# Transformer layer with sparse and differential attention and a gated feed-forward network

A Trainium2 kernel in Tile, and a series of changes to it. Each change is traced through the code, then its result is given.

The kernel computes one layer for 1024 tokens: projections, sparse attention (`nsa_units`) and differential attention (`diff_units`), an output projection with layer norm, then a gated feed-forward part and a second layer norm. Float32 operands are split into a high and a low part, and `mm3` adds three matmuls per product; the gate, up and down products use a seven-product block scheme. Attention runs in phases: each unit has a `front` and a later `back`, and `pump` inserts filler work such as projections for the coming phase. Attention results go to the DRAM tile `mix_d`, which `out_start` reads row by row. Slots are shared by tag, and the framework derives semaphores and slot waits from the order of reads and writes in the code.

## The inputs

The reference program's inputs, by name, type and shape:

~~~text
x: float32 [1, 1024, 1024]
w_in: float32 [1, 1024, 2840]
diff_lq1: float32 [1, 64]
diff_lk1: float32 [1, 64]
diff_lq2: float32 [1, 64]
diff_lk2: float32 [1, 64]
diff_subln_g: float32 [1, 128]
cmp_pe_k: float32 [1, 32, 64]
cmp_w1_k: float32 [1, 2048, 128]
cmp_w2_k: float32 [1, 128, 64]
cmp_pe_v: float32 [1, 32, 64]
cmp_w1_v: float32 [1, 2048, 128]
cmp_w2_v: float32 [1, 128, 64]
w_out: float32 [1, 1024, 1024]
ln1_g: float32 [1, 1024]
ln1_b: float32 [1, 1024]
w_gate: float32 [1, 1024, 2816]
w_up: float32 [1, 1024, 2816]
w_down: float32 [1, 2816, 1024]
ln2_g: float32 [1, 1024]
ln2_b: float32 [1, 1024]
~~~

## The kernel

This version passes the check below. Parts that the changes do not touch are left out, as marked.

~~~python
import math
from contextlib import ExitStack
import numpy as np
import concourse.bass as bass
import concourse.tile as tile
from concourse import mybir
from concourse.masks import make_identity
from concourse._compat import with_exitstack
F32 = mybir.dt.float32
F32R = mybir.dt.float32r
AF = mybir.ActivationFunctionType
ALU = mybir.AluOpType
AX = mybir.AxisListType
P = 128
T = 1024
DM = 1024
NB = T // P
KT = DM // P
DFF = 2816
NF = DFF // P
NCMP = 63
WIN_BLOCKS = 5
AHEAD = 1.25
BACK_LATER = 60
FILL_LATER = 2000
BIG = 1.0e30
ALPHA = float(np.float32(2.0 ** 0.25))
LAM_INIT = 0.8 - 0.6 * math.exp(-0.3 * 0)
SLOPES = [float(v) for v in (2.0 ** (-8.0 * (np.arange(12) + 1) / 12)).astype(np.float32)]
EPS = 1e-5
@with_exitstack
def layer_kernel(ctx: ExitStack, tc: tile.TileContext, xT, x, w_t, w_vg, w_dv, lam_in, subln,
                 pe, w1, w2, w_out, ln1, w_gate, w_up, w_down, ln2, out):
    nc = tc.nc
    const = ctx.enter_context(tc.tile_pool(name="const", bufs=1))
    big = ctx.enter_context(tc.tile_pool(name="big", bufs=8))
    slots = ctx.enter_context(tc.tile_pool(name="slots", bufs=1))
    psum = ctx.enter_context(tc.tile_pool(name="psum", bufs=1, space=bass.MemoryType.PSUM))
    dram = ctx.enter_context(tc.tile_pool(name="dram", bufs=1, space=bass.MemoryType.DRAM))
    def ps_s():
        return psum.tile([P, 512], F32, tag="S", name="psS", bufs=2)
    def ps_t():
        return psum.tile([P, 512], F32, tag="T", name="psT", bufs=3)
    def ps_o():
        return psum.tile([P, 512], F32, tag="O", name="psO", bufs=1)
    def ps_m():
        return psum.tile([P, 512], F32, tag="M", name="psM", bufs=2)
    def slot(n, dt=F32R):
        return slots.tile([P, 1024], dt, tag=f"slot{n}", name=f"slot{n}", bufs=1)
    def w_tile(dt=F32R):
        return slots.tile([P, 1024], dt, tag="w", name="w", bufs=5)
    mix_d = dram.tile([NB, P, KT, P], F32, name="mix_d")
    wo_d = dram.tile([2, 4, P, 1024], F32, name="wo_d")
    x1_d = dram.tile([NB, P, DM], F32, name="x1_d")
    a_d = dram.tile([NF // 2, 7, P, 512], F32, name="a_d")
    t_d = dram.tile([NF // 2, 7, P, 512], F32, name="t_d")
    def split(src, hi, lo, l_eng="dve"):
        nc.scalar.copy(hi, src)
        eng = nc.vector if l_eng == "dve" else nc.gpsimd
        eng.tensor_sub(lo, src, hi.bitcast(F32))
    def load_split(src, hi, lo, n=1024, l_eng="dve", land=None, pieces=1):
        raw = land or w_tile(F32)
        for k in range(pieces):
            cs = slice(k * n // pieces, (k + 1) * n // pieces)
            nc.sync.dma_start(raw[:, cs], src[:, cs])
            split(raw[:, cs], hi[:, cs], lo[:, cs], l_eng)
        return hi, lo
    def load_split_here(src, hi, lo, l_eng="dve", order=(0,)):
        n = 1024 // len(order)
        for k in order:
            raw = lo[:, k * n:(k + 1) * n].bitcast(F32)
            nc.sync.dma_start(raw, src[:, k * n:(k + 1) * n])
            split(raw, hi[:, k * n:(k + 1) * n], lo[:, k * n:(k + 1) * n], l_eng)
        return hi, lo
    def w_tiles():
        lo = w_tile()
        return w_tile(), lo
    def big_tile(dt=F32R):
        return big.tile([P, 2, 1024], dt, tag="big", name="big")
    def big_tiles():
        t = big_tile()
        return [t[:, 0, :], t[:, 1, :]]
    def mm3(acc, ah, al, bh, bl, first, last, more=False):
        nc.tensor.matmul(acc, lhsT=ah, rhs=bh, start=first, stop=False, skip_group_check=more)
        nc.tensor.matmul(acc, lhsT=ah, rhs=bl, start=False, stop=False, skip_group_check=more)
        nc.tensor.matmul(acc, lhsT=al, rhs=bh, start=False, stop=last, skip_group_check=more)
    ident = const.tile([P, P], F32, name="ident")
    make_identity(nc, ident)
    mhalf = const.tile([P, 8], F32, name="mhalf")
# ... lines 90 to 94 left out
    xs = {}
    def load_x(hf, kp, pieces=1):
        xs[hf, kp] = load_split(xT[hf, kp], *big_tiles(), land=slot((0, 1, 6, 7)[kp], F32), pieces=pieces)
    def x_at(k, t0, n):
# ... lines 99 to 101 left out
    with ExitStack() as ctx_a:
        pa = ctx_a.enter_context(tc.tile_pool(name="pa", bufs=1))
        def small(shape, tag, bufs, dt=F32):
            return pa.tile(shape, dt, tag=tag, name=tag, bufs=bufs)
# ... lines 106 to 112 left out
        def move(dst, src):
            nc.sync.dma_start(dst.bitcast(F32), src.bitcast(F32))
        def evac_k(out):
            def f(hf, ps):
                cs = slice(hf * 512, (hf + 1) * 512)
                for g in range(2):
                    own = slice(g * 64, g * 64 + 64)
                    other = slice(64 - g * 64, 128 - g * 64)
                    nc.scalar.copy(out[g][own, cs], ps[own])
                    nc.vector.tensor_sub(out[g][other, cs], ps[own], out[g][own, cs].bitcast(F32))
            return f
        def evac_q(q, scale, ps):
# ... lines 125 to 130 left out
        w2s = const.tile([P, 2, 64], F32, name="w2s")
        pes = const.tile([P, 2, 16], F32, name="pes")
        kcc = [const.tile([P, 64], F32R, name=f"kcc{g}") for g in range(2)]
        vcc = [const.tile([P, P], F32R, name=f"vcc{g}") for g in range(2)]
        def compress(c, A):
            blk = [slot(6 * c + 2 + n, F32) for n in range(2)]
            for jh in range(2):
                bv = blk[jh].rearrange("p (j g n) -> p j g n", j=8, g=2)
                nc.gpsimd.memset(bv[:, :, :, 63:64], 0.0)
                for g in range(2):
                    src = A[g].rearrange("p (n j s) -> p j n s", j=8, s=2)[:, :, :, 0]
                    lo = src[:, :, jh:jh + 63]
                    nc.gpsimd.tensor_add(bv[:, :, g, 0:63], lo,
                                         pes[:, c, jh * 8:(jh + 1) * 8].unsqueeze(2).to_broadcast([P, 8, 63]))
            w1s = []
            for jh in range(2):
                w = slot(6 * c + 4 + jh, F32)
                nc.sync.dma_start(w, w1[:, c, jh, :])
                w1s.append(w)
            hp = ps_m()
            for jh in range(2):
                for j in range(8):
                    nc.tensor.matmul(hp[:, :P], lhsT=w1s[jh][:, j * P:(j + 1) * P],
                                     rhs=blk[jh][:, j * P:(j + 1) * P],
                                     start=(jh == 0 and j == 0), stop=(jh == 1 and j == 7))
            xg = small([P, P], "tmp", 3)
            sg = small([P, P], "ms", 2)
# ... lines 158 to 180 left out
        def evac_c(A):
            def f(hf, ps):
                for g in range(2):
                    src = ps[g * 64:g * 64 + 64]
                    c0 = hf * 512
                    nc.scalar.copy(A[g][0:64, c0:c0 + 512], src)
                    if hf == 0:
                        nc.vector.tensor_copy(A[g][64:128, 0:511], src[:, 1:512])
                    else:
                        nc.vector.tensor_copy(A[g][64:128, 511:1023], src)
            return f
        dsel = pa.tile([P, 1024], F32, tag="dsel", name="dsel", bufs=1)
        dwin = pa.tile([P, 640], F32, tag="dwin", name="dwin", bufs=1)
        qscale = pa.tile([P, 12], F32, tag="qscale", name="qscale", bufs=1)
        valid = pa.tile([P, 8], F32, tag="valid", name="valid", bufs=1)
        lam = pa.tile([P, 4], F32, tag="lam", name="lam", bufs=1)
        g08 = pa.tile([P, 1], F32, tag="g08", name="g08", bufs=1)
        gates = pa.tile([P, 8, 24], F32, tag="gates", name="gates", bufs=1)
        def masks():
            nc.gpsimd.iota(dsel, pattern=[[-1, 1024]], base=896, channel_multiplier=1,
                           allow_small_or_imprecise_dtypes=True)
            nc.gpsimd.affine_select(dsel, dsel, pattern=[[-1, 1024]], base=896, channel_multiplier=1,
                                    compare_op=ALU.is_ge, fill=BIG)
            nc.gpsimd.iota(dwin, pattern=[[-1, 640]], base=512, channel_multiplier=1,
                           allow_small_or_imprecise_dtypes=True)
            nc.gpsimd.affine_select(dwin, dwin, pattern=[[-1, 640]], base=512, channel_multiplier=1,
                                    compare_op=ALU.is_ge, fill=BIG)
            nc.gpsimd.affine_select(dwin, dwin, pattern=[[1, 640]], base=-1, channel_multiplier=-1,
                                    compare_op=ALU.is_ge, fill=BIG)
            for n in range(12):
                heads = (4 + 2 * n, 5 + 2 * n) if n < 4 else (n // 2 - 2, n // 2 - 2)
                for a in range(2):
                    nc.gpsimd.memset(qscale[a * 64:(a + 1) * 64, n:n + 1], -1.0 / (8.0 * SLOPES[heads[a]]))
            nc.gpsimd.memset(valid, 1.0)
            nc.gpsimd.affine_select(valid, valid, pattern=[[128, 8]], base=-31, channel_multiplier=1,
                                    compare_op=ALU.is_ge, fill=0.0)
            lv = small([P, 256], "tmp", 3).rearrange("p (n d) -> p n d", n=4)
            nc.sync.dma_start(lv, lam_in.unsqueeze(0).to_broadcast([P, 4, 64]))
            pr = small([P, P], "ms", 2).rearrange("p (n d) -> p n d", n=2)
            nc.vector.tensor_mul(pr[:, 0, :], lv[:, 0, :], lv[:, 1, :])
            nc.vector.tensor_mul(pr[:, 1, :], lv[:, 2, :], lv[:, 3, :])
            nc.vector.reduce_sum(lam[:, 0:2], pr, axis=AX.X)
            nc.scalar.activation(lam[:, 2:4], lam[:, 0:2], AF.Exp)
            nc.vector.tensor_sub(lam[:, 0:1], lam[:, 3:4], lam[:, 2:3])
            nc.vector.tensor_scalar(lam[:, 0:1], lam[:, 0:1], -LAM_INIT, None, op0=ALU.add)
            nc.sync.dma_start(g08, subln)
            nc.vector.tensor_scalar(g08, g08, 1.0 - LAM_INIT, None, op0=ALU.mult)
# ... lines 228 to 231 left out
        def scores(q, k, k0, width, dist, slope, m, t):
            n = (width + 511) // 512
            w = width // n
            for h in range(n):
# ... lines 236 to 239 left out
                if h == 0 and n == 2:
                    m0 = pa.tile([P, 1], F32, tag="m0", name="m0", bufs=4)
# ... lines 242 to 245 left out
        def t_tiles(width):
            if width <= 512:
                t = pa.tile([P, 1024], F32, tag="t", name="t", bufs=6)
                return [t[:, 0:512], t[:, 512:1024]]
            return [pa.tile([P, 1024], F32, tag="t", name="t", bufs=6) for _ in range(2)]
        def exps(t, width, m, r):
            nc.scalar.activation(t[:, :width], t[:, :width], AF.Exp, bias=m, scale=-1.0, accum_out=r)
        def pt_tile():
            return pa.tile([P, 1024], F32R, tag="pt", name="pt", bufs=3)
# ... lines 255 to 266 left out
        def nsa_units(p, qt, K, V):
# ... lines 268 to 271 left out
            def cmp_front(hf):
                pc = pa.tile([P, 2, 4, 64], F32, tag="pc", name="pc", bufs=2)
# ... lines 274 to 293 left out
                state[hf] = pc
            def make(i, kind):
                nb = i + 1 if kind == 0 else min(i + 1, WIN_BLOCKS)
                j0 = i + 1 - nb
# ... lines 298 to 314 left out
                def back(fill):
                    if kind == 0:
                        state["po"] = po = ps_o()
                        ptc = transposed([state[i // 4][:, a, i % 4, :] for a in range(2)], rows=64)
                        nc.tensor.matmul(po[:, :256], lhsT=vcc[g], rhs=ptc[:, 0, :256], start=True, stop=False)
                    po = state["po"]
                    for jj in range(0, nb, 2):
                        js = range(jj, min(jj + 2, nb))
                        pt = transposed([ts[a][:, j * P:(j + 1) * P] for j in js for a in range(2)])
                        for n, j in enumerate(js):
                            v = V[kind][:, (j0 + j) * P:(j0 + j + 1) * P]
                            last = kind == 1 and j == nb - 1
                            nc.tensor.matmul(po[:, :256], lhsT=v, rhs=pt[:, 0, n * 256:(n + 1) * 256],
                                             start=False, stop=False)
                            nc.tensor.matmul(po[:, :256], lhsT=v, rhs=pt[:, 1, n * 256:(n + 1) * 256],
                                             start=False, stop=last)
                        fill((jj + len(js)) / nb)
                    if kind == 1:
                        tmp = small([P, 256], "tmp", 3)[0:64, :]
                        nc.scalar.copy(tmp, po[64:128, :256])
                        nc.vector.tensor_add(tmp, po[0:64, :256], tmp)
                        for a in range(2):
                            nc.sync.dma_start(mix_d[i, a * 64:(a + 1) * 64, 4 + p, :], tmp[:, a * P:(a + 1) * P])
# ... lines 338 to 340 left out
        def diff_units(h, qt, kd, V):
            slope = SLOPES[h]
            state = {}
            def make(i):
                hf, i4 = divmod(i, 4)
                width = (i + 1) * P
# ... lines 347 to 363 left out
                def back(fill):
                    if i4 == 0:
                        state["orow"] = small([P, 4, P], "od", 2)
                        state["ss"] = small([P, 4], "ss", 2)
                    orow, ss = state["orow"], state["ss"]
                    po = ps_o()
                    for j4 in range(0, i + 1, 4):
                        js = range(j4, min(j4 + 4, i + 1))
                        pt = transposed([ts[0][:, j * P:(j + 1) * P] for j in js])
                        for n, j in enumerate(js):
                            v = V[j // 2][:, (j % 2) * 512 + (h % 2) * 256:(j % 2) * 512 + (h % 2 + 1) * 256]
                            nc.tensor.matmul(po[:, :256], lhsT=pt[:, 0, n * P:(n + 1) * P], rhs=v,
                                             start=(j == 0), stop=False)
                            nc.tensor.matmul(po[:, :256], lhsT=pt[:, 1, n * P:(n + 1) * P], rhs=v,
                                             start=False, stop=(j == i))
                        fill((j4 + len(js)) / (i + 1))
                    tmp = small([P, P], "ms", 2)
                    nc.scalar.copy(tmp, po[:, 128:256])
                    nc.vector.tensor_add(orow[:, i4, :], po[:, 0:128], tmp)
                    nc.scalar.activation(tmp, orow[:, i4, :], AF.Square, accum_out=ss[:, i4:i4 + 1])
                    if i4 == 3:
                        late.append(lambda: finish(orow, ss, state["r0", hf]))
# ... lines 386 to 402 left out
        def proj_steps(w, hf, done):
# ... lines 404 to 408 left out
            done(hf, ps)
        def k_fill(n, where, out, halves=(0, 1)):
            def steps():
                if 0 in halves:
                    out.extend([slot(m) for m in where])
                    out.append(load_split(w_t[n], *w_tiles(), l_eng="pool", pieces=2))
                for hf in halves:
                    yield from proj_steps(out[2], hf, evac_k(out))
            return steps, 5.2 * len(halves)
        def q_tile():
            return pa.tile([P, 1024], F32R, tag="q", name="q", bufs=4)
        def q_fill(n, hf, qt, tiles=w_tiles):
            def steps():
                if hf == 0:
                    qt.append(load_split(w_t[n], *tiles(), l_eng="pool", pieces=2))
                w = qt[0]
                def done(_, ps):
                    q = [q_tile() for _ in range(2)]
                    evac_q(q, qscale[:, n - 4:n - 3], ps)
                    qt.append(q)
                yield from proj_steps(w, hf, done)
            return steps, 5.2
        def dv_fill(pair, where, out, blocks):
            def steps():
                parts = [(*load_split(w_dv[pair, :, kk, :], *w_tiles(), l_eng="pool", pieces=2), 4 * kk, 4) for kk in range(2)]
                for i in blocks:
                    if i % 2 == 0:
                        out.append(slot(where[i // 2]))
                    ps = ps_m()
                    yield from proj_rows(parts, 256, i, ps)
                    dst = out[i // 2][:, (i % 2) * 512:(i % 2 + 1) * 512].rearrange("p (h s e) -> p h s e", h=2, s=2)
                    split(ps[:, :256].rearrange("p (h e) -> p h e", h=2), dst[:, :, 0, :], dst[:, :, 1, :])
            return steps, 2.61 * len(blocks)
        acc, wo, lnp = [None] * NB, {}, []
        def wo_copy(nh):
            def steps():
                for kp in range(KT // 2):
                    nc.sync.dma_start(wo_d[nh, kp], w_out[nh, kp])
                    yield 0.0
            return steps, 0.0
        def wo_fill(nh):
            def steps():
                for kp in range(KT // 2):
                    wo[nh, kp] = load_split_here(wo_d[nh, kp], *big_tiles(), l_eng="pool", order=(0, 1))
                yield 0.0
            return steps, 0.0
        mix_rows = {}
        def out_start(i):
            acc[i] = slot((8, 9, 10, 11, 4, 2, 3, 5)[i], F32)
            nc.sync.dma_start(acc[i], x[i * P:(i + 1) * P, :])
            mix_rows[i] = load_split_here(mix_d[i].rearrange("p k t -> p (k t)"), *w_tiles(),
                                           "dve" if i < 4 else "pool", order=(1, 0))
        def out_half(i, nh, ps):
            m = mix_rows[i]
            cs = slice(nh * 512, (nh + 1) * 512)
            for k in (4, 5, 6, 7, 0, 1, 2, 3):
                ks = slice(k * P, (k + 1) * P)
                ws = slice((k % 2) * 512, (k % 2 + 1) * 512)
                w = wo[nh, k // 2]
                mm3(ps, m[0][:, ks], m[1][:, ks], w[0][:, ws], w[1][:, ws], k == 4, k == 3)
                yield 0.65
            nc.vector.scalar_tensor_tensor(acc[i][:, cs], acc[i][:, cs], ALPHA, ps, op0=ALU.mult, op1=ALU.add)
        def norm1(i, **kw):
            layer_norm(acc[i], **kw)
            nc.sync.dma_start(x1_d[i], acc[i])
        def out_fill(i, normed):
            def steps():
                out_start(i)
                for nh in range(2):
                    yield from out_half(i, nh, ps_m())
                if normed:
                    norm1(i)
            return steps, 10.4
        def norm_params(src):
            lnp[:] = [slot(0, F32), slot(1, F32)]
            for n in range(2):
                nc.sync.dma_start(lnp[n], src[n].unsqueeze(0).to_broadcast([P, DM]))
        def layer_norm(y, store=None, vector_only=False, st=None):
            if st is None:
                st = norm_stats(y, None, 1)
            norm_stats(y, st, 0)
            mv = const.tile([P, 4], F32, tag="mv", name="mv", bufs=2)
            nc.vector.bn_aggr(mv[:, 0:2], st)
            rsqrt(mv[:, 2:3], mv[:, 1:2], 1.0)
            if vector_only:
                for hf in range(2):
                    cs = slice(hf * 512, (hf + 1) * 512)
                    nc.vector.scalar_tensor_tensor(y[:, cs], y[:, cs], mv[:, 0:1], lnp[0][:, cs],
                                                   op0=ALU.subtract, op1=ALU.mult)
                    nc.vector.scalar_tensor_tensor(y[:, cs], y[:, cs], mv[:, 2:3], lnp[1][:, cs],
                                                   op0=ALU.mult, op1=ALU.add)
                    if store is not None:
                        nc.sync.dma_start(store[:, cs], y[:, cs])
                return
            nc.vector.tensor_scalar(mv[:, 3:4], mv[:, 0:1], mv[:, 2:3], -1.0, op0=ALU.mult, op1=ALU.mult)
            nc.scalar.activation(y, y, AF.Identity, bias=mv[:, 3:4], scale=mv[:, 2:3])
            nc.gpsimd.tensor_mul(y, y, lnp[0])
            nc.vector.tensor_add(y, y, lnp[1])
            if store is not None:
                nc.sync.dma_start(store, y)
        def norm_stats(y, st, hf):
            if st is None:
                st = const.tile([P, 2, 6], F32, tag="st", name="st", bufs=4)
            nc.vector.bn_stats(st[:, hf, :], y[:, hf * 512:(hf + 1) * 512])
            return st
        def ln_fill(rows):
            def steps():
                norm_params(ln1)
                for i in rows:
                    norm1(i)
                yield 0.0
            return steps, 0.0
        def t_tile(dt=F32R):
            return pa.tile([P, 1024], dt, tag="t", name="t", bufs=6)
        warm = ps_o()
        for _ in range(8):
            nc.tensor.matmul(warm[:, :P], lhsT=ident, rhs=ident, start=True, stop=True)
        xs[0, 0], raw_x = big_tiles(), slot(0, F32)
        w3, raw_w = [w_tiles()], w_tile(F32)
        for k in range(2):
            cs = slice(k * 512, (k + 1) * 512)
            nc.sync.dma_start(raw_x[:, cs], xT[0, 0][:, cs])
            nc.sync.dma_start(raw_w[:, cs], w_t[0][:, cs])
            for raw, t in ((raw_x, xs[0, 0]), (raw_w, w3[0])):
                split(raw[:, cs], t[0][:, cs], t[1][:, cs])
        w3.append(load_split(w_t[1], *w_tiles(), land=slot(8, F32), l_eng="pool", pieces=2))
        w3.append(load_split(w_t[2], t_tile(), t_tile(), land=slot(9, F32), l_eng="pool", pieces=2))
        for hf in range(2):
            for kp in range(KT // 2):
                if hf or kp:
                    load_x(hf, kp)
        nc.sync.dma_start(w2s, w2)
        nc.sync.dma_start(pes, pe)
        masks()
        A = [[t_tile(F32) for _ in range(2)] for _ in range(2)]
        K = [[slot(0), slot(1)], []]
        evacs = (evac_c(A[0]), evac_c(A[1]), evac_k(K[0]))
        for hf in range(2):
            ps3 = [f() for f in (ps_s, ps_m, ps_t)]
            for k in range(KT):
                ks = slice(k * P, (k + 1) * P)
                for n in range(3):
                    mm3(ps3[n], w3[n][0][:, ks], w3[n][1][:, ks], *x_at(k, hf * 512, 512), k == 0, k == KT - 1)
            for n in range(3):
                evacs[n](hf, ps3[n])
# ... lines 554 to 557 left out
        first_q = q_fill(4, 0, qn[0], lambda: [q_tile(), q_tile()])[0]()
        next(first_q)
        parts = []
        for k0, nk in ((0, 3), (3, 3), (6, 2)):
            n = nk * 280
            hi, lo = (t_tile(), t_tile()) if k0 else (pt_tile(), pt_tile())
            load_split(w_vg[:, k0 * 280:k0 * 280 + n], hi, lo, n)
            parts.append((hi, lo, k0, nk))
        for _ in first_q:
            pass
        gelu = [compress(c, A[c]) for c in range(2)]
        V = [[slot(n) for n in sl] for sl in ((2, 3), (4, 5))]
# ... lines 570 to 583 left out
        for h in range(8):
            nc.vector.tensor_mul(gates[:, :, 3 * h], gates[:, :, 3 * h], valid)
        def nsa(p):
            return lambda: nsa_units(p, qn[p], K[p // 2], [V[0][p // 2], V[1][p // 2]])
        made = {}
        def diff(h, first=0, last=NB):
            def f():
                if h not in made:
                    made[h] = diff_units(h, qd[h], kd[h], vd[h // 2])
                return made[h][first:last]
            return f
        def qf(p, hf):
            return q_fill(4 + p, hf, qn[p])
        def kf(hf):
            return k_fill(3, (6, 7), K[1], (hf,))
        def qdf(h, hf, tiles=w_tiles):
            return q_fill(8 + 2 * h, hf, qd[h], tiles)
        def kdf(h, hf):
            return k_fill(9 + 2 * h, ((0, 1), (2, 4))[h % 2], kd[h], (hf,))
        def dvf(pair, blocks):
            return dv_fill(pair, ((8, 9, 10, 11), (6, 7, 3, 5))[pair], vd[pair], blocks)
        held = []
        def finish_held():
            while held:
                held.pop(0)()
        def held_fill():
            def steps():
                tc.cur_priority -= FILL_LATER
                finish_held()
                tc.cur_priority += FILL_LATER
                yield 0.0
            return steps, 0.0
        phases = [
            (nsa(0), [qf(0, 1), kf(0), qf(1, 0), kf(1)], 1, 0, 1),
            (nsa(1), [qf(1, 1), dvf(0, range(8)), wo_copy(0), qf(2, 0)], 1, 0, 1),
            (nsa(2), [qf(2, 1), kdf(0, 0), wo_copy(1), qf(3, 0), kdf(0, 1)], 1, 0, 1),
            (nsa(3), [qf(3, 1), kdf(1, 0), qdf(0, 0), kdf(1, 1)], 1, 0, 1),
            (diff(0), [qdf(0, 1), dvf(1, range(4)), qdf(1, 0)], 1, 0, 1),
            (diff(1), [qdf(1, 1), dvf(1, range(4, 8)), kdf(2, 0), kdf(2, 1), qdf(2, 0)], 1, 0, 1),
            (diff(2, 0, 4), [kdf(3, 0), kdf(3, 1), qdf(3, 0)], 0, 0, 2),
            (diff(3, 0, 4), [qdf(2, 1)], 0, 0, 2),
            (diff(2, 4), [wo_fill(0), qdf(3, 1), wo_fill(1), held_fill(), out_fill(0, False), out_fill(1, False)], 0, 0, 2),
            (diff(3, 4), [ln_fill((0, 1)), out_fill(2, True), out_fill(3, True)], 0, 0, 2),
        ]
        pending = []
        def finish_unit(pump):
            held.extend(late)
            late.clear()
            if pending:
                back, base, size = pending.pop(0)
                tc.cur_priority += BACK_LATER
                back(lambda part: pump and pump(base + part * size))
                tc.cur_priority -= BACK_LATER
            finish_held()
        for make, fillers, due, after, look in phases:
            units = make()
            total = sum(u[2] for u in units[:-1])
            due_cost = sum(f[1] for f in fillers[:due])
            rate = sum(f[1] for f in fillers) / total if after == 0 else sum(f[1] for f in fillers[due:]) / (total - after)
            queue = [f[0] for f in fillers]
            run = {"gen": None, "spent": 0.0, "closed": 0}
            def pump(at, first=0):
                if after:
                    goal = due_cost * min(1.0, at / after) + max(0.0, at - after) * rate
                else:
                    goal = at * rate * AHEAD
                while run["spent"] < goal or run["closed"] < first:
                    if run["gen"] is None:
                        if not queue:
                            return
                        run["gen"] = queue.pop(0)()
                    tc.cur_priority += FILL_LATER
                    c = next(run["gen"], None)
                    tc.cur_priority -= FILL_LATER
                    if c is None:
                        run["gen"] = None
                        run["closed"] += 1
                    else:
                        run["spent"] += c
            at = 0.0
            for n, (front, back, cost) in enumerate(units):
                if n == len(units) // 2:
                    pump(0, due)
                front()
                pending.append((back, at, cost))
                while len(pending) > look:
                    finish_unit(pump)
                at += cost
            pump(1e9, 99)
            pending = [(p[0], 0.0, 0.0) for p in pending]
        while pending or late:
            finish_unit(None)
    pb = ctx.enter_context(tc.tile_pool(name="pb", bufs=1, reuse_waits="tile"))
    LO, HI = slice(0, 512), slice(512, 1024)
    def x_tile(name):
        return [pb.tile([P, 4, 512], F32R, tag=name, name=name)]
    def x_big():
        return [big_tile().rearrange("p a (b n) -> p (a b) n", n=512)]
    def x_slots(n):
        return [w_tile().rearrange("p (k n) -> p k n", n=512) for _ in range(n)]
    X = {n: (x_tile(f"x{n}h"), x_tile(f"x{n}l")) for n in ("11", "21")}
    def x_put(name, i, rows):
        tp = ps_t()
        for k in range(4):
            nc.tensor.transpose(tp[:, k * P:(k + 1) * P], rows[:, k * P:(k + 1) * P], ident)
        src = tp.rearrange("p (k t) -> p k t", t=P)
        h, l = X[name]
        n = 4 // len(h)
        cs = slice((i % 4) * P, (i % 4 + 1) * P)
        for j in range(len(h)):
            split(src[:, j * n:(j + 1) * n], h[j][:, :, cs], l[j][:, :, cs])
    def half_tile(n):
        return pb.tile([P, 512], F32, tag=f"half{n}", name=f"half{n}")
    def x_sums(i):
        b11, b21 = acc[i - 4][:, LO], acc[i - 4][:, HI]
        b12, b22 = acc[i][:, LO], acc[i][:, HI]
        t3, t2 = half_tile(2 * (i % 2)), half_tile(2 * (i % 2) + 1)
        nc.vector.tensor_sub(b11, b12, b11)
        nc.vector.tensor_sub(t3, b22, b12)
        x_put("T3", i, t3)
        nc.vector.tensor_sub(t2, b22, b11)
        x_put("T2", i, t2)
        nc.gpsimd.tensor_sub(b21, b21, t2)
    def out_half_now(i, nh, ps):
        for _ in out_half(i, nh, ps):
            pass
    for i in (4, 5):
        out_start(i)
    for i in range(4):
        x_put("11", i, acc[i][:, LO])
        x_put("21", i, acc[i][:, HI])
        if i == 2:
            for nh in range(2):
                out_half_now(4, nh, ps_s())
            norm1(4)
    for n in ("T3", "T2"):
        X[n] = (x_tile(f"x{n}h"), x_tile(f"x{n}l"))
    for nh in range(2):
        out_half_now(5, nh, ps_m())
    x_sums(4)
    norm1(5)
    for i in (6, 7):
        out_start(i)
        out_half_now(i, 0, ps_s())
    x_sums(5)
    X["22"] = (x_big(), x_big())
    out_half_now(6, 1, ps_m())
    norm1(6)
    for i in (4, 5):
        x_put("22", i, acc[i][:, HI])
    out_half_now(7, 1, ps_m())
    x_sums(6)
    norm1(7, vector_only=True)
    x_put("22", 6, acc[6][:, HI])
    turns = {"banks": 0, "gate": 0}
    def banks():
        turns["banks"] += 1
        return [ps_s(), ps_s(), ps_m(), ps_m()] if turns["banks"] % 2 else [ps_o(), ps_t(), ps_t(), ps_t()]
    def product(bank, op, name, more=False):
        for k in range(4):
            n = 4 // len(X[name][0])
            bh, bl = (t[k // n][:, k % n, :] for t in X[name])
            ks = slice(k * P, (k + 1) * P)
            mm3(bank, op[0][:, ks], op[1][:, ks], bh, bl, not more and k == 0, k == 3, more)
    def one_op(n, src):
        t = slot(n)
        split(src, t[:, LO], t[:, HI])
        return t[:, LO], t[:, HI]
    def two_ops(raw):
        t = big_tiles()
        split(raw, *t)
        return [[v[:, part] for v in t] for part in (LO, HI)]
    def gate_up(u, w, f, sa):
        raw1, raw2 = slot((6, 7)[u % 2], F32), slot(0, F32) if u % 2 else w_tile(F32)
        nc.sync.dma_start(raw1, w[f])
        nc.sync.dma_start(raw2, w[f + 1])
# ... lines 760 to 793 left out
    def down_weights(p):
        f1, f2 = slot(11, F32), slot(9, F32)
        nc.sync.dma_start(f1, w_down[2 * p])
        nc.sync.dma_start(f2, w_down[2 * p + 1])
        for n, t in ((0, f1[:, LO]), (1, f2[:, LO]), (2, f2[:, HI])):
            nc.sync.dma_start(t_d[p, n], t)
        nc.vector.tensor_sub(f1[:, HI], f2[:, HI], f1[:, HI])
        nc.vector.tensor_add(f1[:, LO], f1[:, HI], f1[:, LO])
        nc.vector.tensor_sub(f2[:, HI], f2[:, HI], f1[:, LO])
        nc.vector.tensor_sub(f2[:, LO], f2[:, LO], f1[:, LO])
        for n, t in ((1, f2[:, HI]), (2, f1[:, LO]), (3, f1[:, HI]), (4, f2[:, LO])):
            nc.sync.dma_start(t_d[p, 2 + n], t)
    def hidden_operands(p, g):
        a11, a21, a12, a22 = g[0][:, LO], g[0][:, HI], g[1][:, LO], g[1][:, HI]
        q0, q1 = slot(10, F32), slot(11, F32)
        nc.sync.dma_start(a_d[p, 0], a11)
        nc.sync.dma_start(a_d[p, 1], a12)
        nc.sync.dma_start(a_d[p, 2], a22)
        nc.vector.tensor_sub(a21, a11, a21)
        nc.vector.tensor_sub(q0[:, LO], a22, a21)
        nc.vector.tensor_add(q0[:, HI], q0[:, LO], a11)
        nc.vector.tensor_sub(q1[:, LO], a12, q0[:, LO])
        for n, t in ((3, a21), (2, q0[:, LO]), (1, q0[:, HI]), (4, q1[:, LO])):
            nc.sync.dma_start(a_d[p, 2 + n], t)
    for p in range(NF // 2):
        f = 2 * p
        g = [gate_tile() for _ in range(2)]
        gate, up = gate_up(f, w_gate, f, half_tile(0)), gate_up(f + 1, w_up, f, half_tile(1))
        next(gate)
        if p == 0:
            x_sums(7)
            X["T1"] = (x_big(), x_big())
            next(up)
        next(gate)
        if p == 0:
            for i in range(4, 8):
                x_put("T1", i, acc[i - 4][:, LO])
            x_put("22", 7, acc[7][:, HI])
            X["T4"] = (x_slots(2), x_slots(2))
            for i in range(4):
                x_put("T4", i, acc[i][:, HI])
        for t, cs in zip(g, next(gate)):
            for c, part in zip(cs, (LO, HI)):
                nc.scalar.activation(t[:, part], c, AF.Silu)
        if p > 0:
            next(up)
            down_weights(p - 1)
        next(up)
        cu = next(up)
        for n in range(2):
            for c, part in zip(cu[n], (LO, HI)):
                eng = nc.vector if (n, part) == (0, LO) else nc.gpsimd
                eng.tensor_mul(g[n][:, part], c, g[n][:, part])
        hidden_operands(p, g)
    down_weights(NF // 2 - 1)
    A_AT = {1: 0, 2: 1, 4: 2, 5: 3, 6: 4, 7: 5, 3: 6}
    B_AT = {1: 0, 2: 1, 3: 2, 5: 3, 6: 4, 7: 5, 4: 6}
    n_step = [0]
    X_TAGS = ["x11h", "x11l", "x21h", "x21l", "xT3h", "xT3l", "xT2h", "xT2l"]
    PLACES = X_TAGS[:6] + ["big"] * 4 + X_TAGS[6:] + ["big"] * 4
    def place():
        n_step[0] += 1
        return PLACES[(n_step[0] - 1) % len(PLACES)]
    def down_operand(n, p, where):
        op = big_tile() if where == "big" else pb.tile([P, 2, 1024], F32R, tag=where, name="op")
        raw = op[:, 1, :].bitcast(F32)
        nc.sync.dma_start(raw[:, LO], a_d[p, A_AT[n]])
        nc.sync.dma_start(raw[:, HI], t_d[p, B_AT[n]])
        split(raw, op[:, 0, :], op[:, 1, :])
        return op
    def mm_down(bank, op, j, first, last, more):
        js = slice(j * P, (j + 1) * P)
        mm3(bank, op[:, 0, js], op[:, 1, js], op[:, 0, HI], op[:, 1, HI], first, last, more)
    NP = NF // 2
    def down(n, bs, more=False):
        for p in range(NP):
            op = down_operand(n, p, place())
            for j in range(4):
                mm_down(bs[j], op, j, not more and p == 0, p == NP - 1, more)
    def halves(*n):
        return [t[:, part] for t in [slot(k, F32) for k in n] for part in (LO, HI)]
    def residual(i, t):
        acc[i] = t
        nc.sync.dma_start(t, x1_d[i])
    def add_to(i, part, src):
        dst = acc[i][:, part]
        nc.vector.scalar_tensor_tensor(dst, dst, ALPHA, src, op0=ALU.mult, op1=ALU.add)
    us, ws = halves(5, 9), halves(10, 11)
    bs = banks()
    down(1, bs)
    for j in range(4):
        nc.scalar.copy(us[j], bs[j])
        residual(j, slot((2, 4, 3, 6)[j], F32))
    down(2, bs, True)
    for j in range(4):
        add_to(j, LO, bs[j])
    bs = banks()
    down(6, bs)
    for j in range(4):
        nc.vector.tensor_add(us[j], bs[j], us[j])
        residual(j + 4, w_tile(F32))
    norm_params(ln2)
    bs = banks()
    down(5, bs)
    for j in range(4):
        nc.vector.tensor_add(ws[j], bs[j], us[j])
    down(3, bs, True)
    for j in range(4):
        add_to(j, HI, bs[j])
        nc.gpsimd.tensor_add(acc[j][:, HI], acc[j][:, HI], us[j])
        layer_norm(acc[j], out[j * P:(j + 1) * P, :])
    bs = banks()
    ops = []
    for p in range(NP):
        op = down_operand(7, p, X_TAGS[p % 8])
        for j in range(4):
            mm_down(bs[j], op, j, p == 0, p == NP - 1, False)
        ops.append(down_operand(4, p, "big" if p < 8 else X_TAGS[p - 5]))
    st = []
    for j in range(4):
        add_to(j + 4, HI, bs[j])
        nc.vector.tensor_add(acc[j + 4][:, HI], acc[j + 4][:, HI], ws[j])
        add_to(j + 4, LO, bs[j])
        nc.vector.tensor_add(acc[j + 4][:, LO], acc[j + 4][:, LO], us[j])
        st.append(norm_stats(acc[j + 4], None, 1))
    bs = banks()
    for j in range(4):
        for p, op in enumerate(ops):
            mm_down(bs[j], op, j, p == 0, p == NP - 1, False)
        dst = acc[j + 4][:, LO]
        nc.vector.tensor_add(dst, dst, bs[j])
        layer_norm(acc[j + 4], out[(j + 4) * P:(j + 5) * P, :], vector_only=True, st=st[j])
def _cols(w, start, n):
    return w[:, start:start + n].reshape(KT, P, n).transpose(1, 0, 2)
def _layout(inputs):
    a = {k: np.asarray(v) for k, v in inputs.items()}
    x = a["x"][0]
    w = a["w_in"][0]
    OFF_DQ, OFF_DK, OFF_DV, OFF_NQ = 0, 512, 1024, 1536
    OFF_CK, OFF_CV, OFF_SK, OFF_SV, OFF_WK, OFF_WV, OFF_G = 2048, 2176, 2304, 2432, 2560, 2688, 2816
    starts = [OFF_NQ + P * n for n in range(4)]
    for h in range(4):
        starts += [OFF_DQ + P * h, OFF_DK + P * h]
    cols = [_cols(w, s, P) for s in (OFF_CK, OFF_CV)]
    cols += [np.concatenate([_cols(w, s + 64 * g, 64) for s in (OFF_SK, OFF_WK)], axis=2) for g in range(2)]
    cols += [_cols(w, s, P) for s in starts]
    w_t = np.stack([c.reshape(P, KT * P) for c in cols])
    w_vg = np.concatenate([_cols(w, OFF_SV, P), _cols(w, OFF_WV, P), _cols(w, OFF_G, 24)], axis=2)
    w_dv = np.stack([_cols(w, OFF_DV + 256 * n, 256).reshape(P, 2, 1024) for n in range(2)])
    pe = np.stack([a["cmp_pe_" + c][0].reshape(16, P).T for c in "kv"], axis=1)
    w1 = np.stack([a["cmp_w1_" + c][0].reshape(2, 8, P, P).transpose(2, 0, 1, 3).reshape(P, 2, 1024)
                   for c in "kv"], axis=1)
    w2 = np.stack([a["cmp_w2_" + c][0] for c in "kv"], axis=1)
    tiles = lambda m: m.reshape(KT, P, NF, P).transpose(2, 1, 0, 3).reshape(NF, P, KT * P)
    return {
        "xT": x.T.reshape(4, 2, P, 2, 512).transpose(3, 0, 2, 1, 4).reshape(2, 4, P, 1024),
        "x": x,
        "w_t": w_t,
        "w_vg": w_vg.reshape(P, KT * 280),
        "w_dv": w_dv,
        "lam": np.stack([a["diff_" + n][0] for n in ("lq1", "lk1", "lq2", "lk2")]),
        "subln": a["diff_subln_g"][0].reshape(P, 1),
        "pe": pe,
        "w1": w1,
        "w2": w2,
        "w_out": a["w_out"][0].reshape(4, 2, P, 2, 512).transpose(3, 0, 2, 1, 4).reshape(2, 4, P, 1024),
        "ln1": np.stack([a["ln1_g"][0], a["ln1_b"][0]]),
        "w_gate": tiles(a["w_gate"][0]),
        "w_up": tiles(a["w_up"][0]),
        "w_down": a["w_down"][0].reshape(NF, P, DM),
        "ln2": np.stack([a["ln2_g"][0], a["ln2_b"][0]]),
    }
def kernel(**inputs):
# ... lines 967 to 970 left out
    for name, a in _layout(inputs).items():
        a = np.ascontiguousarray(a)
        arrays[f"in_{name}_dram"] = a
        args.append(nc.dram_tensor(f"in_{name}_dram", a.shape, mybir.dt.from_np(a.dtype), kind="ExternalInput").ap())
    args.append(nc.dram_tensor("out_0_dram", (T, DM), F32, kind="ExternalOutput").ap())
# ... lines 976 to 980 left out
~~~

## The check

Each version is built for the chip and then run in the instruction-level simulator with its race detector on. The run must end, and the outputs must be finite and agree with the reference within bounds. A version can fail by a data race (a PSUM bank conflict among them), a semaphore race, a deadlock, NaN or inf, wrong values, a read of memory that it has not written, or a refusal by the build. The simulator fills memory that was never written with NaN and refuses most reads of bytes that still belong to an earlier tile. Tile gives a tile its slot at its first write; tiles of one tag take their slots in the order in which the code first writes them, while other ready work may be reordered; a deadlock over slots is found when the kernel is built.

## Change 1, to the kernel above

~~~diff
--- before.py
+++ after.py
@@ -140,7 +140,7 @@
                 for g in range(2):
                     src = A[g].rearrange("p (n j s) -> p j n s", j=8, s=2)[:, :, :, 0]
                     lo = src[:, :, jh:jh + 63]
-                    nc.gpsimd.tensor_add(bv[:, :, g, 0:63], lo,
+                    nc.vector.tensor_add(bv[:, :, g, 0:63], lo,
                                          pes[:, c, jh * 8:(jh + 1) * 8].unsqueeze(2).to_broadcast([P, 8, 63]))
             w1s = []
             for jh in range(2):
@@ -456,8 +456,7 @@
         def out_start(i):
             acc[i] = slot((8, 9, 10, 11, 4, 2, 3, 5)[i], F32)
             nc.sync.dma_start(acc[i], x[i * P:(i + 1) * P, :])
-            mix_rows[i] = load_split_here(mix_d[i].rearrange("p k t -> p (k t)"), *w_tiles(),
-                                           "dve" if i < 4 else "pool", order=(1, 0))
+            mix_rows[i] = load_split_here(mix_d[i].rearrange("p k t -> p (k t)"), *w_tiles(), order=(1, 0))
         def out_half(i, nh, ps):
             m = mix_rows[i]
             cs = slice(nh * 512, (nh + 1) * 512)
~~~

The change moves the position-encoding add in `compress` from `nc.gpsimd` to `nc.vector`, and makes the split in `out_start` subtract on the vector engine for every row. Two things are to be checked: whether the add into `bv` is ordered against the memset of `bv` and the matmuls reading `blk`, and whether the in-place subtract on `lo` in `load_split_here` runs only after `hi` is copied.

Each `blk[jh]` has 1024 columns, viewed as 8 × 2 × 64. The gpsimd `memset` writes column 63 of every group, 16 columns. The two vector adds write 0 to 62, which is 2 × 8 × 63 = 1008. The writes are disjoint and cover all 1024 columns, and the eight slices `blk[jh][:, j * P:(j + 1) * P]` read exactly these. The matmuls follow in the code, so their tracked read dependency waits for both engines. The highest column that `lo` reads is 63 × 16 + 14 = 1022, which `evac_c` writes on both partition halves. The block is complete when it is read.

In `load_split_here`, `raw` is `lo` viewed as F32. `split` first issues `nc.scalar.copy(hi, src)`, and the subtract takes `hi` as an input, so it waits for that copy; a finished copy has also finished reading `src`. The subtract's source and destination addresses are equal, and the Trainium skill, "VectorE: DVE Perf Modes", gives `tensor_tensor` no two-port mode, so one stream replaces each element in place. Both 512-column pieces come out right.

Verdict: it passes the check.

Result: the version passed the check.

## Change 2, on top of change 1

~~~diff
--- before.py
+++ after.py
@@ -21,6 +21,7 @@
 NCMP = 63
 WIN_BLOCKS = 5
 AHEAD = 1.25
+LOOK = 1
 BACK_LATER = 60
 FILL_LATER = 2000
 BIG = 1.0e30
@@ -519,17 +520,8 @@
             return steps, 0.0
         def t_tile(dt=F32R):
             return pa.tile([P, 1024], dt, tag="t", name="t", bufs=6)
-        warm = ps_o()
-        for _ in range(8):
-            nc.tensor.matmul(warm[:, :P], lhsT=ident, rhs=ident, start=True, stop=True)
-        xs[0, 0], raw_x = big_tiles(), slot(0, F32)
-        w3, raw_w = [w_tiles()], w_tile(F32)
-        for k in range(2):
-            cs = slice(k * 512, (k + 1) * 512)
-            nc.sync.dma_start(raw_x[:, cs], xT[0, 0][:, cs])
-            nc.sync.dma_start(raw_w[:, cs], w_t[0][:, cs])
-            for raw, t in ((raw_x, xs[0, 0]), (raw_w, w3[0])):
-                split(raw[:, cs], t[0][:, cs], t[1][:, cs])
+        w3 = [load_split(w_t[0], *w_tiles(), pieces=2)]
+        load_x(0, 0, 2)
         w3.append(load_split(w_t[1], *w_tiles(), land=slot(8, F32), l_eng="pool", pieces=2))
         w3.append(load_split(w_t[2], t_tile(), t_tile(), land=slot(9, F32), l_eng="pool", pieces=2))
         for hf in range(2):
@@ -613,16 +605,16 @@
                 yield 0.0
             return steps, 0.0
         phases = [
-            (nsa(0), [qf(0, 1), kf(0), qf(1, 0), kf(1)], 1, 0, 1),
-            (nsa(1), [qf(1, 1), dvf(0, range(8)), wo_copy(0), qf(2, 0)], 1, 0, 1),
-            (nsa(2), [qf(2, 1), kdf(0, 0), wo_copy(1), qf(3, 0), kdf(0, 1)], 1, 0, 1),
-            (nsa(3), [qf(3, 1), kdf(1, 0), qdf(0, 0), kdf(1, 1)], 1, 0, 1),
-            (diff(0), [qdf(0, 1), dvf(1, range(4)), qdf(1, 0)], 1, 0, 1),
-            (diff(1), [qdf(1, 1), dvf(1, range(4, 8)), kdf(2, 0), kdf(2, 1), qdf(2, 0)], 1, 0, 1),
-            (diff(2, 0, 4), [kdf(3, 0), kdf(3, 1), qdf(3, 0)], 0, 0, 2),
-            (diff(3, 0, 4), [qdf(2, 1)], 0, 0, 2),
-            (diff(2, 4), [wo_fill(0), qdf(3, 1), wo_fill(1), held_fill(), out_fill(0, False), out_fill(1, False)], 0, 0, 2),
-            (diff(3, 4), [ln_fill((0, 1)), out_fill(2, True), out_fill(3, True)], 0, 0, 2),
+            (nsa(0), [qf(0, 1), kf(0), qf(1, 0), kf(1)], 1, 0),
+            (nsa(1), [qf(1, 1), dvf(0, range(8)), wo_copy(0), qf(2, 0)], 1, 0),
+            (nsa(2), [qf(2, 1), kdf(0, 0), wo_copy(1), qf(3, 0), kdf(0, 1)], 1, 0),
+            (nsa(3), [qf(3, 1), kdf(1, 0), qdf(0, 0), kdf(1, 1)], 1, 0),
+            (diff(0), [qdf(0, 1), dvf(1, range(4)), qdf(1, 0)], 1, 0),
+            (diff(1), [qdf(1, 1), dvf(1, range(4, 8)), kdf(2, 0), kdf(2, 1), qdf(2, 0)], 1, 0),
+            (diff(2, 0, 4), [kdf(3, 0), kdf(3, 1), qdf(3, 0)], 0, 0),
+            (diff(3, 0, 4), [qdf(2, 1)], 0, 0),
+            (diff(2, 4), [wo_fill(0), qdf(3, 1), wo_fill(1), held_fill(), out_fill(0, False), out_fill(1, False)], 0, 0),
+            (diff(3, 4), [ln_fill((0, 1)), out_fill(2, True), out_fill(3, True)], 0, 0),
         ]
         pending = []
         def finish_unit(pump):
@@ -634,7 +626,7 @@
                 back(lambda part: pump and pump(base + part * size))
                 tc.cur_priority -= BACK_LATER
             finish_held()
-        for make, fillers, due, after, look in phases:
+        for make, fillers, due, after in phases:
             units = make()
             total = sum(u[2] for u in units[:-1])
             due_cost = sum(f[1] for f in fillers[:due])
@@ -665,14 +657,15 @@
                     pump(0, due)
                 front()
                 pending.append((back, at, cost))
-                while len(pending) > look:
+                if len(pending) > LOOK:
                     finish_unit(pump)
                 at += cost
             pump(1e9, 99)
             pending = [(p[0], 0.0, 0.0) for p in pending]
         while pending or late:
             finish_unit(None)
-    pb = ctx.enter_context(tc.tile_pool(name="pb", bufs=1, reuse_waits="tile"))
+    x_work = ExitStack()
+    pb = x_work.enter_context(tc.tile_pool(name="pb", bufs=1, reuse_waits="tile"))
     LO, HI = slice(0, 512), slice(512, 1024)
     def x_tile(name):
         return [pb.tile([P, 4, 512], F32R, tag=name, name=name)]
@@ -702,7 +695,7 @@
         x_put("T3", i, t3)
         nc.vector.tensor_sub(t2, b22, b11)
         x_put("T2", i, t2)
-        nc.gpsimd.tensor_sub(b21, b21, t2)
+        nc.vector.tensor_sub(b21, b21, t2)
     def out_half_now(i, nh, ps):
         for _ in out_half(i, nh, ps):
             pass
@@ -845,16 +838,16 @@
                 eng.tensor_mul(g[n][:, part], c, g[n][:, part])
         hidden_operands(p, g)
     down_weights(NF // 2 - 1)
+    x_work.close()
+    pc = ctx.enter_context(tc.tile_pool(name="pc", bufs=1, reuse_waits="tile"))
     A_AT = {1: 0, 2: 1, 4: 2, 5: 3, 6: 4, 7: 5, 3: 6}
     B_AT = {1: 0, 2: 1, 3: 2, 5: 3, 6: 4, 7: 5, 4: 6}
     n_step = [0]
-    X_TAGS = ["x11h", "x11l", "x21h", "x21l", "xT3h", "xT3l", "xT2h", "xT2l"]
-    PLACES = X_TAGS[:6] + ["big"] * 4 + X_TAGS[6:] + ["big"] * 4
     def place():
         n_step[0] += 1
-        return PLACES[(n_step[0] - 1) % len(PLACES)]
+        return "big" if n_step[0] > 6 and n_step[0] % 2 else "op"
     def down_operand(n, p, where):
-        op = big_tile() if where == "big" else pb.tile([P, 2, 1024], F32R, tag=where, name="op")
+        op = big_tile() if where == "big" else pc.tile([P, 2, 1024], F32R, tag="op", name="op", bufs=9)
         raw = op[:, 1, :].bitcast(F32)
         nc.sync.dma_start(raw[:, LO], a_d[p, A_AT[n]])
         nc.sync.dma_start(raw[:, HI], t_d[p, B_AT[n]])
@@ -877,12 +870,12 @@
     def add_to(i, part, src):
         dst = acc[i][:, part]
         nc.vector.scalar_tensor_tensor(dst, dst, ALPHA, src, op0=ALU.mult, op1=ALU.add)
-    us, ws = halves(5, 9), halves(10, 11)
+    us, ws = halves(3, 9), halves(10, 11)
     bs = banks()
     down(1, bs)
     for j in range(4):
         nc.scalar.copy(us[j], bs[j])
-        residual(j, slot((2, 4, 3, 6)[j], F32))
+        residual(j, slot((2, 4, 5, 8)[j], F32))
     down(2, bs, True)
     for j in range(4):
         add_to(j, LO, bs[j])
@@ -904,10 +897,10 @@
     bs = banks()
     ops = []
     for p in range(NP):
-        op = down_operand(7, p, X_TAGS[p % 8])
+        op = down_operand(7, p, "op")
         for j in range(4):
             mm_down(bs[j], op, j, p == 0, p == NP - 1, False)
-        ops.append(down_operand(4, p, "big" if p < 8 else X_TAGS[p - 5]))
+        ops.append(down_operand(4, p, "big" if p < 8 else "op"))
     st = []
     for j in range(4):
         add_to(j + 4, HI, bs[j])
@@ -921,7 +914,7 @@
             mm_down(bs[j], op, j, p == 0, p == NP - 1, False)
         dst = acc[j + 4][:, LO]
         nc.vector.tensor_add(dst, dst, bs[j])
-        layer_norm(acc[j + 4], out[(j + 4) * P:(j + 5) * P, :], vector_only=True, st=st[j])
+        layer_norm(acc[j + 4], out[(j + 4) * P:(j + 5) * P, :], vector_only=j >= 2, st=st[j])
 def _cols(w, start, n):
     return w[:, start:start + n].reshape(KT, P, n).transpose(1, 0, 2)
 def _layout(inputs):
~~~

The change simplifies the opening loads, fixes the look-ahead at `LOOK`, and replaces pool `pb` by `pc` for the down projection, with other slots for `us` and the residuals. Two things are to be checked: whether every `finish` of a `mix_d` row is issued before `out_start` reads that row, and whether nine `op` buffers and eight `big` buffers cover the operands that `ops` keeps live.

A head's row 3 or 7 appends `finish` to `late`; the next `finish_unit` moves it to `held` and empties `held` after `back`. With `LOOK = 1`, one unit is carried into each phase after the first. Head 2's row 3 gets its `back` after the first `front` of `diff(3, 0, 4)` and its `finish` one unit later. Head 3's row 3 gets its `back` after the first `front` of `diff(2, 4)` with base and size 0, so the goal is 0 and no filler moves. When fillers next run, `held` contains that `finish`, and `held_fill()` is queued ahead of `out_fill(0, False)`. Rows 4 to 7 start after `while pending or late`. Every `finish` precedes its reader.

An operand takes 8 KB per partition. The printed `pb` tiles take 8 × 8 + 4 × 2 = 72 KB; nine `op` buffers take 72 KB after `x_work.close()`. `ops` keeps eleven operands, eight in `big` and three in `op`. The other eleven `op` tiles of that loop are released by their own matmuls, and neither tag is written afterwards, so no slot wait closes a circle. The slots 3 and 9 of `us`, 10 and 11 of `ws`, 2, 4, 5 and 8 of the residuals and 0 and 1 of `lnp` are all different.

Verdict: it passes the check.

Result: the version passed the check.

## Change 3, on top of change 2

~~~diff
--- before.py
+++ after.py
@@ -531,6 +531,8 @@
         nc.sync.dma_start(w2s, w2)
         nc.sync.dma_start(pes, pe)
         masks()
+        for nh in range(2):
+            nc.sync.dma_start(wo_d[nh], w_out[nh])
         A = [[t_tile(F32) for _ in range(2)] for _ in range(2)]
         K = [[slot(0), slot(1)], []]
         evacs = (evac_c(A[0]), evac_c(A[1]), evac_k(K[0]))
@@ -618,7 +620,7 @@
         ]
         pending = []
         def finish_unit(pump):
-            held.extend(late)
+            held = late[:]
             late.clear()
             if pending:
                 back, base, size = pending.pop(0)
~~~

The change adds two DMAs from `w_out` to `wo_d` after `masks()`, keeping the `wo_copy` fillers, and assigns `held` from a copy of `late` inside `finish_unit`. Two things are to be checked: whether the repeated writes of `wo_d` are ordered among themselves and before the reads in `wo_fill`, and whether `finish_held` calls every closure taken from `late` before `out_start` reads `mix_d`.

The early DMAs write `wo_d[0]` and `wo_d[1]`. `wo_copy(0)` and `wo_copy(1)` write the same blocks with the same values in `nsa(1)` and `nsa(2)`, and `pump(1e9, 99)` closes them there. `wo_fill` comes in `diff(2, 4)`. Overlapping writes and the later reads of one DRAM tile are tracked in code order, so this place holds.

`held = late[:]` makes `held` a local name of `finish_unit`. `finish_held` reads the outer `held`, which was created empty and now receives nothing. `late.clear()` then drops each `finish` closure, and the local copy vanishes on return. The calls in `finish_unit` and in `held_fill` both loop over an empty list, so no `finish` ever runs.

`nsa_units` writes `mix_d` at index `4 + p`, that is 4 to 7; blocks 0 to 3 are the heads' outputs that `finish` should store. `out_start(0)` loads with `order=(1, 0)`: columns 512 to 1023 are written, then columns 0 to 511 are read with every element still unwritten. The load brings in the NaN fill, ahead of the output projection.

Verdict: it produces NaN or inf.

Result: the version produced NaN or inf.

~~~text
NonfiniteError: mix_d_69 has 65536 nan elements, 100%
~~~

## Change 4, on top of change 2

~~~diff
--- before.py
+++ after.py
@@ -441,12 +441,6 @@
                     split(ps[:, :256].rearrange("p (h e) -> p h e", h=2), dst[:, :, 0, :], dst[:, :, 1, :])
             return steps, 2.61 * len(blocks)
         acc, wo, lnp = [None] * NB, {}, []
-        def wo_copy(nh):
-            def steps():
-                for kp in range(KT // 2):
-                    nc.sync.dma_start(wo_d[nh, kp], w_out[nh, kp])
-                    yield 0.0
-            return steps, 0.0
         def wo_fill(nh):
             def steps():
                 for kp in range(KT // 2):
@@ -606,8 +600,8 @@
             return steps, 0.0
         phases = [
             (nsa(0), [qf(0, 1), kf(0), qf(1, 0), kf(1)], 1, 0),
-            (nsa(1), [qf(1, 1), dvf(0, range(8)), wo_copy(0), qf(2, 0)], 1, 0),
-            (nsa(2), [qf(2, 1), kdf(0, 0), wo_copy(1), qf(3, 0), kdf(0, 1)], 1, 0),
+            (nsa(1), [qf(1, 1), dvf(0, range(8)), qf(2, 0)], 1, 0),
+            (nsa(2), [qf(2, 1), kdf(0, 0), qf(3, 0), kdf(0, 1)], 1, 0),
             (nsa(3), [qf(3, 1), kdf(1, 0), qdf(0, 0), kdf(1, 1)], 1, 0),
             (diff(0), [qdf(0, 1), dvf(1, range(4)), qdf(1, 0)], 1, 0),
             (diff(1), [qdf(1, 1), dvf(1, range(4, 8)), kdf(2, 0), kdf(2, 1), qdf(2, 0)], 1, 0),
@@ -914,7 +908,7 @@
             mm_down(bs[j], op, j, p == 0, p == NP - 1, False)
         dst = acc[j + 4][:, LO]
         nc.vector.tensor_add(dst, dst, bs[j])
-        layer_norm(acc[j + 4], out[(j + 4) * P:(j + 5) * P, :], vector_only=j >= 2, st=st[j])
+        layer_norm(acc[j + 4], out[(j + 4) * P:(j + 5) * P, :], vector_only=j == 3, st=st[j])
 def _cols(w, start, n):
     return w[:, start:start + n].reshape(KT, P, n).transpose(1, 0, 2)
 def _layout(inputs):
~~~

The change deletes `wo_copy` and its two filler entries, and sends row `j == 2` of the last loop down the non-`vector_only` path of `layer_norm`. Two things are to be checked: whether every block of `wo_d` that `wo_fill` loads has been written by then, and whether the other `layer_norm` path, given `st[j]`, normalizes and stores the whole row.

`wo_copy` contained `nc.sync.dma_start(wo_d[nh, kp], w_out[nh, kp])` for `kp` 0 to 3, and its two filler entries covered `nh` 0 and 1, all eight blocks. The diff removes the function and both entries and adds no DMA into `wo_d`. `wo_fill(0)` and `wo_fill(1)` stay in the `diff(2, 4)` phase. The first positive goal in that phase starts `wo_fill(0)`, whose `load_split_here(wo_d[nh, kp], ...)` uses `order=(0, 1)`. Its first DMA reads columns 0 to 511 of `wo_d[0, 0]` on 128 partitions, and none of these bytes was written. The load brings in the NaN fill there, before any output projection.

The other place holds. `st[2][:, 1, :]` was filled from the finished `HI` half, `norm_stats(y, st, 0)` adds the finished `LO` half, and the `Identity` activation, gpsimd multiply, vector add and final DMA each cover all 1024 columns of `acc[6]`. That code comes at the very end, so the unwritten weights are met first.

Verdict: it produces NaN or inf.

Result: the version produced NaN or inf.

~~~text
NonfiniteError: wo_d_70 has 65536 nan elements, 100%
~~~

## Change 5, on top of change 2

~~~diff
--- before.py
+++ after.py
@@ -441,12 +441,6 @@
                     split(ps[:, :256].rearrange("p (h e) -> p h e", h=2), dst[:, :, 0, :], dst[:, :, 1, :])
             return steps, 2.61 * len(blocks)
         acc, wo, lnp = [None] * NB, {}, []
-        def wo_copy(nh):
-            def steps():
-                for kp in range(KT // 2):
-                    nc.sync.dma_start(wo_d[nh, kp], w_out[nh, kp])
-                    yield 0.0
-            return steps, 0.0
         def wo_fill(nh):
             def steps():
                 for kp in range(KT // 2):
@@ -531,6 +525,8 @@
         nc.sync.dma_start(w2s, w2)
         nc.sync.dma_start(pes, pe)
         masks()
+        for nh in range(2):
+            nc.sync.dma_start(wo_d[nh], w_out[nh])
         A = [[t_tile(F32) for _ in range(2)] for _ in range(2)]
         K = [[slot(0), slot(1)], []]
         evacs = (evac_c(A[0]), evac_c(A[1]), evac_k(K[0]))
@@ -593,39 +589,29 @@
             return k_fill(9 + 2 * h, ((0, 1), (2, 4))[h % 2], kd[h], (hf,))
         def dvf(pair, blocks):
             return dv_fill(pair, ((8, 9, 10, 11), (6, 7, 3, 5))[pair], vd[pair], blocks)
-        held = []
-        def finish_held():
-            while held:
-                held.pop(0)()
-        def held_fill():
-            def steps():
-                tc.cur_priority -= FILL_LATER
-                finish_held()
-                tc.cur_priority += FILL_LATER
-                yield 0.0
-            return steps, 0.0
         phases = [
             (nsa(0), [qf(0, 1), kf(0), qf(1, 0), kf(1)], 1, 0),
-            (nsa(1), [qf(1, 1), dvf(0, range(8)), wo_copy(0), qf(2, 0)], 1, 0),
-            (nsa(2), [qf(2, 1), kdf(0, 0), wo_copy(1), qf(3, 0), kdf(0, 1)], 1, 0),
+            (nsa(1), [qf(1, 1), dvf(0, range(8)), qf(2, 0)], 1, 0),
+            (nsa(2), [qf(2, 1), kdf(0, 0), qf(3, 0), kdf(0, 1)], 1, 0),
             (nsa(3), [qf(3, 1), kdf(1, 0), qdf(0, 0), kdf(1, 1)], 1, 0),
             (diff(0), [qdf(0, 1), dvf(1, range(4)), qdf(1, 0)], 1, 0),
             (diff(1), [qdf(1, 1), dvf(1, range(4, 8)), kdf(2, 0), kdf(2, 1), qdf(2, 0)], 1, 0),
             (diff(2, 0, 4), [kdf(3, 0), kdf(3, 1), qdf(3, 0)], 0, 0),
             (diff(3, 0, 4), [qdf(2, 1)], 0, 0),
-            (diff(2, 4), [wo_fill(0), qdf(3, 1), wo_fill(1), held_fill(), out_fill(0, False), out_fill(1, False)], 0, 0),
+            (diff(2, 4), [wo_fill(0), qdf(3, 1), wo_fill(1), out_fill(0, False), out_fill(1, False)], 0, 0),
             (diff(3, 4), [ln_fill((0, 1)), out_fill(2, True), out_fill(3, True)], 0, 0),
         ]
         pending = []
         def finish_unit(pump):
-            held.extend(late)
+            held = late[:]
             late.clear()
             if pending:
                 back, base, size = pending.pop(0)
                 tc.cur_priority += BACK_LATER
                 back(lambda part: pump and pump(base + part * size))
                 tc.cur_priority -= BACK_LATER
-            finish_held()
+            for f in held:
+                f()
         for make, fillers, due, after in phases:
             units = make()
             total = sum(u[2] for u in units[:-1])
@@ -914,7 +900,7 @@
             mm_down(bs[j], op, j, p == 0, p == NP - 1, False)
         dst = acc[j + 4][:, LO]
         nc.vector.tensor_add(dst, dst, bs[j])
-        layer_norm(acc[j + 4], out[(j + 4) * P:(j + 5) * P, :], vector_only=j >= 2, st=st[j])
+        layer_norm(acc[j + 4], out[(j + 4) * P:(j + 5) * P, :], vector_only=j == 3, st=st[j])
 def _cols(w, start, n):
     return w[:, start:start + n].reshape(KT, P, n).transpose(1, 0, 2)
 def _layout(inputs):
~~~

The change replaces `wo_copy` by two early DMAs, removes `held_fill` and `finish_held` so that `finish_unit` runs the copied `late` closures after `back`, and narrows `vector_only` to `j == 3`. Two things are to be checked: whether `wo_d` is fully written before `wo_fill` reads it, and whether each `finish` has written its `mix_d` rows before an `out_fill` pumped inside `back` reads them.

The DMAs into `wo_d[0]` and `wo_d[1]` write four blocks of 128 × 1024 each, the whole tile. They precede `wo_fill` in the code, and its reads depend on them. This place holds.

Head 3's row 3 is carried out of `diff(3, 0, 4)`. Its `back` runs after the first `front` of `diff(2, 4)` with base and size 0, so nothing is pumped and `late` gains its `finish`. The next `finish_unit` copies that closure to `held`, but calls `back` for head 2's row 4 before `for f in held`. Inside it `fill` pumps. The fillers cost 5.2 + 10.4 + 10.4 = 26.0, so the goal ends at 1.25 × 26.0 = 32.5 times row 4's share of `total`. `out_fill(0, False)` opens past 5.2, a share of 0.16; rows 4, 5 and 6 have 5, 6 and 7 blocks, and with costs in that ratio row 4's share is 5 of 18, or 0.28.

`out_start(0)` thus reads `mix_d[0]` while head 3's `finish` is still uncalled. In the half with columns 0 to 511, one block of 128 columns is unwritten and arrives as NaN.

Verdict: it produces NaN or inf.

Result: the version produced NaN or inf.

~~~text
NonfiniteError: mix_d_69 has 16384 nan elements, 25%
~~~

## Change 6, on top of change 2

~~~diff
--- before.py
+++ after.py
@@ -441,12 +441,6 @@
                     split(ps[:, :256].rearrange("p (h e) -> p h e", h=2), dst[:, :, 0, :], dst[:, :, 1, :])
             return steps, 2.61 * len(blocks)
         acc, wo, lnp = [None] * NB, {}, []
-        def wo_copy(nh):
-            def steps():
-                for kp in range(KT // 2):
-                    nc.sync.dma_start(wo_d[nh, kp], w_out[nh, kp])
-                    yield 0.0
-            return steps, 0.0
         def wo_fill(nh):
             def steps():
                 for kp in range(KT // 2):
@@ -531,6 +525,8 @@
         nc.sync.dma_start(w2s, w2)
         nc.sync.dma_start(pes, pe)
         masks()
+        for nh in range(2):
+            nc.sync.dma_start(wo_d[nh], w_out[nh])
         A = [[t_tile(F32) for _ in range(2)] for _ in range(2)]
         K = [[slot(0), slot(1)], []]
         evacs = (evac_c(A[0]), evac_c(A[1]), evac_k(K[0]))
@@ -606,8 +602,8 @@
             return steps, 0.0
         phases = [
             (nsa(0), [qf(0, 1), kf(0), qf(1, 0), kf(1)], 1, 0),
-            (nsa(1), [qf(1, 1), dvf(0, range(8)), wo_copy(0), qf(2, 0)], 1, 0),
-            (nsa(2), [qf(2, 1), kdf(0, 0), wo_copy(1), qf(3, 0), kdf(0, 1)], 1, 0),
+            (nsa(1), [qf(1, 1), dvf(0, range(8)), qf(2, 0)], 1, 0),
+            (nsa(2), [qf(2, 1), kdf(0, 0), qf(3, 0), kdf(0, 1)], 1, 0),
             (nsa(3), [qf(3, 1), kdf(1, 0), qdf(0, 0), kdf(1, 1)], 1, 0),
             (diff(0), [qdf(0, 1), dvf(1, range(4)), qdf(1, 0)], 1, 0),
             (diff(1), [qdf(1, 1), dvf(1, range(4, 8)), kdf(2, 0), kdf(2, 1), qdf(2, 0)], 1, 0),
@@ -914,7 +910,7 @@
             mm_down(bs[j], op, j, p == 0, p == NP - 1, False)
         dst = acc[j + 4][:, LO]
         nc.vector.tensor_add(dst, dst, bs[j])
-        layer_norm(acc[j + 4], out[(j + 4) * P:(j + 5) * P, :], vector_only=j >= 2, st=st[j])
+        layer_norm(acc[j + 4], out[(j + 4) * P:(j + 5) * P, :], vector_only=j == 3, st=st[j])
 def _cols(w, start, n):
     return w[:, start:start + n].reshape(KT, P, n).transpose(1, 0, 2)
 def _layout(inputs):
~~~

The change replaces the `wo_copy` fillers by two DMAs from `w_out` to `wo_d` after `masks()`, and narrows `vector_only` in the last loop to `j == 3`. Two things are to be checked: whether row `j == 2` is normalized and stored whole by the scalar and gpsimd path with `st[j]`, and whether both halves of `wo_d` are written before `wo_fill` loads them.

For `j == 2` the row is `acc[6]`. The loop before adds `bs[j]` and `ws[j]` into its `HI` half and then calls `norm_stats(acc[j + 4], None, 1)`, which fills `st[:, 1, :]`. Four such tiles are live and the `st` tag has four buffers. The last loop adds only to `LO`; `layer_norm` then fills `st[:, 0, :]`, and `bn_aggr` sees both halves. With `mv[:, 3:4]` equal to minus mean times `mv[:, 2:3]`, the `Identity` activation gives the centred, scaled row over 1024 columns. The gpsimd multiply by `lnp[0]`, the vector add of `lnp[1]` and the DMA follow one another through tracked reads of `y`. Output rows 768 to 895 are stored whole.

`wo_d[nh]` and `w_out[nh]` both have shape `[4, P, 1024]`, so two DMAs write the eight blocks. `wo_fill` reads them in `diff(2, 4)`, later in the code, and waits for the DMA completions through the tracked dependency. The removed fillers cost 0.0 and used no slot, so the other fillers keep their order and rate.

Verdict: it passes the check.

Result: the version passed the check.
